# A change to a kernel

A Trainium2 kernel in raw Bass. Each change is traced through the code before it is run; then its result is given, and at the end why.

## The inputs

From the reference program:

~~~python
D_MODEL = 1024
BATCH = 1
SEQ = 512
DEPTH = 2
GRID_W = 64
CTX_LEN = 256
MLA_HEADS = 8
MLA_NOPE = 64
MLA_ROPE = 32
MLA_QK = MLA_NOPE + MLA_ROPE
MLA_V = 64
MLA_Q_RANK = 768
MLA_KV_RANK = 256
MLA_WIDTH = MLA_HEADS * MLA_V
MLA_SCALE = 1.0 / math.sqrt(MLA_QK)
NA_HEADS = 4
NA_HEAD_DIM = 64
NA_WIDTH = NA_HEADS * NA_HEAD_DIM
NA_WIN_R = 8
NA_WIN_C = 16
NA_SCALE = 1.0 / math.sqrt(NA_HEAD_DIM)
POOL_WINDOWS = (2, 4, 8, 16)
POOL_GROUPS = 4
POOL_GROUP_DIM = 64
POOL_WIDTH = POOL_GROUPS * POOL_GROUP_DIM
MIX_WIDTH = MLA_WIDTH + NA_WIDTH + POOL_WIDTH
IN_COLS = MLA_Q_RANK + MLA_KV_RANK + MLA_ROPE + 3 * NA_WIDTH + POOL_WIDTH
D_FF = 2816
N_MOD = 9
ROPE_BASE = 10000.0
Q_BLOCK = 128
EPS = 1e-6
kernel_name = "hybrid_mla_natten_pool_macaron_dit"
_drawn_inputs = setup_inputs
def setup_inputs(seed: int = 0) -> dict:
    key = jax.random.key(seed)
    ks = jax.random.split(key, 24)
    f32 = jnp.float32
    L = DEPTH
    def nrm(k, shape, s):
        return jax.random.normal(k, shape, f32) * s
    return {
        "x": nrm(ks[0], (BATCH, SEQ, D_MODEL), 1.0),
        "c": nrm(ks[1], (BATCH, D_MODEL), 1.0),
        "ctx": nrm(ks[2], (BATCH, CTX_LEN, D_MODEL), 1.0),
        "c_ctx": nrm(ks[3], (D_MODEL,), 1.0),
        "w_mod": nrm(ks[4], (L, D_MODEL, N_MOD * D_MODEL), 0.5 * D_MODEL ** -0.5),
        "b_mod": nrm(ks[5], (L, N_MOD * D_MODEL), 0.02),
        "w_ffn_gate": nrm(ks[6], (L, 2, D_MODEL, D_FF), D_MODEL ** -0.5),
        "w_ffn_up": nrm(ks[7], (L, 2, D_MODEL, D_FF), D_MODEL ** -0.5),
        "w_ffn_down": nrm(ks[8], (L, 2, D_FF, D_MODEL), D_FF ** -0.5),
        "w_in": nrm(ks[9], (L, D_MODEL, IN_COLS), D_MODEL ** -0.5),
        "g_cq": 1.0 + nrm(ks[10], (L, MLA_Q_RANK), 0.05),
        "w_q_up": nrm(ks[11], (L, MLA_Q_RANK, MLA_HEADS * MLA_QK), MLA_Q_RANK ** -0.5),
        "g_ckv": 1.0 + nrm(ks[12], (L, MLA_KV_RANK), 0.05),
        "w_kv_up": nrm(ks[13], (L, MLA_KV_RANK, MLA_HEADS * (MLA_NOPE + MLA_V)), MLA_KV_RANK ** -0.5),
        "g_mla_q": 1.0 + nrm(ks[14], (L, MLA_QK), 0.05),
        "g_mla_k": 1.0 + nrm(ks[15], (L, MLA_QK), 0.05),
        "g_na_q": 1.0 + nrm(ks[16], (L, NA_HEAD_DIM), 0.05),
        "g_na_k": 1.0 + nrm(ks[17], (L, NA_HEAD_DIM), 0.05),
        "na_rpb": nrm(ks[18], (L, NA_HEADS, 2 * NA_WIN_R - 1, 2 * NA_WIN_C - 1), 0.1),
        "w_pool": nrm(ks[19], (L, POOL_GROUPS, POOL_GROUP_DIM, POOL_GROUP_DIM), POOL_GROUP_DIM ** -0.5),
        "pool_scale": 1.0 + nrm(ks[20], (L, POOL_WIDTH), 0.05),
        "w_out": nrm(ks[21], (L, MIX_WIDTH, D_MODEL), MIX_WIDTH ** -0.5),
    }
def setup_inputs(seed=0):
    import zlib
    import numpy as np
    out = dict(_drawn_inputs(seed))
    spreads = {}
    factors = {'ctx': 3.042,
     'g_cq': 8.0,
     'g_ckv': 8.0,
     'g_mla_q': 8.0,
     'g_mla_k': 8.0,
     'g_na_q': 8.0,
     'g_na_k': 8.0,
     'na_rpb': 25.055,
     'pool_scale': 5.949}
    for name, (base, spread) in spreads.items():
        noise = np.random.default_rng([zlib.crc32(name.encode()), seed]).standard_normal(out[name].shape)
        drawn = base * np.exp(spread * noise) if base else spread * noise
        out[name] = __import__('jax').numpy.asarray(drawn.astype(out[name].dtype))
    for name, factor in factors.items():
        out[name] = (out[name] * factor).astype(out[name].dtype)
    return out
~~~

## The kernel

This version passes the check below. Parts that the changes do not touch are left out, as marked.

~~~python
from contextlib import ExitStack
import numpy as np
import concourse.bass as bass
from concourse import mybir
F32 = mybir.dt.float32
F32R = mybir.dt.float32r
ALU = mybir.AluOpType
ACT = mybir.ActivationFunctionType
AX_X = mybir.AxisListType.X
P = 128
D_MODEL = 1024
KD = D_MODEL // P
SEQ, CTX = 512, 256
# ... lines 14 to 17 left out
MLA_HEADS, NOPE, ROPE, V_DIM = 8, 64, 32, 64
QK = NOPE + ROPE
Q_RANK, KV_RANK = 768, 256
MLA_SCALE = QK ** -0.5
NA_HEADS, NA_DIM, WIN_R, WIN_C = 4, 64, 8, 16
# ... lines 23 to 28 left out
MOD_TILES = N_MOD * KD
# ... lines 30 to 37 left out
NEAR = [(0, 2), (0, 3), (1, 4), (2, 4)]
BIAS_FIRST = [0, 2 * P, 2 * P, 5 * P]
# ... lines 40 to 43 left out
POOLW = PAD + CTX + PAD + SEQ + PAD
# ... lines 45 to 62 left out
HALF_Q = MLA_HEADS // 2 * QK
KV_COLS = MLA_HEADS * (NOPE + V_DIM)
VN_PITCH = NA_WIDTH + ROPE
WREG = 2 * 2304
PIECES = [("qn", KD, 2560, NA_WIDTH, c * P, P) for c in range(2)] + [("kn", KD, 0, NA_WIDTH, c * P, P) for c in range(2)] + \
# ... lines 68 to 71 left out
T_P = len(MIX_TILES)
# ... lines 73 to 136 left out
def program(nc, x, c, ctx_in, c_ctx, w_mod, w_mod_rows, b_mod, w_gate, w_up, w_down, w_in, g_cq, w_q_up, g_ckv, w_kv_up,
            g_mla_q, g_mla_k, g_na_q, g_na_k, na_rpb, w_pool, pool_scale, w_out,
            k_ident, k_cos, k_sin, k_invcnt, out):
    with ExitStack() as ctx:
        def sem(name):
            return ctx.enter_context(nc.semaphore(name))
# ... lines 143 to 183 left out
        sqk = sb("sqk", [P, 2, MLA_HEADS * NOPE], F32, "scratch", 0)
        sg = sb("sg", [P, TOK], F32, "scratch", 0)
        sf = sb("sf", [P, TOK], F32, "scratch", 2 * TOK * 4)
        q_f = sb("q_f", [P, MLA_HEADS, TOK], F32, "harea", 0)
        x_grid = xT[:, :, 0:SEQ].rearrange("p k (g r c) -> p k r g c", g=COL_GROUPS, r=ROWS)
        k_f = sb("k_f", [P, MLA_HEADS, TOK], F32, "harea", KD * TOK * 4)
        q_st = sb("q_st", [P, 3, HALF_Q], F32, "harea", KD * TOK * 4)
        turned = sb("turned", [P, 2, MLA_HEADS // 2 * ROPE], F32, "harea", (KD * TOK + 3 * HALF_Q) * 4)
        k_st = sb("k_st", [P, 3, MLA_HEADS * QK], F32, "wring", hi_at + 2304 * 4)
# ... lines 193 to 201 left out
        v_both = sb("v_both", [P, TOK // P, MLA_HEADS, 2 * V_DIM], F32R, "sarea", 0)
# ... lines 203 to 214 left out
        prob = sb("prob", [P, 3, TOK], F32, "wring", 8 * TOK * 4)
        att_set = [[sb(n, [P, TOK], F32R, at, off * TOK * 4) for n, at, off in places]
                   for places in ((("qs_hi0", "sarea", 8), ("qs_lo0", "sarea", 9), ("ks_hi0", "sarea", 10),
                                   ("ks_lo0", "sarea", 11)),
                                  (("qs_hi1", "sarea", 12), ("qs_lo1", "sarea", 13), ("ks_hi1", "wring", 11),
                                   ("ks_lo1", "wring", 12)))]
        ident_r = sb("ident_r", [P, P], F32R)
        na_tt = sb("na_tt", [P, 2, BIAS_COLS], F32, "scratch", 0)
        na_lo = sb("na_lo", [P, 2, BIAS_COLS], F32R, "scratch", 0)
        na_hi = sb("na_hi", [P, 2, BIAS_COLS], F32R, "wring", 13 * TOK * 4)
        mod_raw = sb("mod_raw", [P, 2, D_MODEL], F32)
        cs_rows = sb("cs_rows", [P, 2, D_MODEL], F32)
        yp_f = sb("yp_f", [P, 2, TOK], F32, "mod_raw", 0)
        cos_t = sb("cos_t", [P, SEQ // P, ROPE], F32)
        sin_t = sb("sin_t", [P, SEQ // P, ROPE], F32)
        gain_r = sb("gain_r", [P, DEPTH, 2, ROPE], F32)
        turn = sb("turn", [P, 2, 2, SEQ // P, ROPE], F32, "mod_raw", 2 * TOK * 4)
        kr_t = sb("kr_t", [P, TOK // P, ROPE], F32)
        kr_n = sb("kr_n", [P, TOK // P, ROPE], F32)
        kr_tmp = sb("kr_tmp", [P, SEQ // P, ROPE], F32)
        u_stat = sb("u_stat", [P, 2, 4, MLA_HEADS], F32)
        c_stat = sb("c_stat", [P, 7, 8], F32)
        stat = sb("stat", [P, STATS, 2], F32)
        heads_rec = sb("heads_rec", [P, 2, SEQ // P + CTX // P, 2], F32)
        nstat = sb("nstat", [P, 2, TOK // P], F32)
        ident = sb("ident", [P, P], F32)
        ones = sb("ones", [P, P], F32)
        eps = sb("eps", [P, 1], F32)
        mod_first = sb("mod_first", [P, KD, START_MOD * P], F32, "sarea", 0)
        mod_rows = sb("mod_rows", [P, START_MOD // MOD_GROUP, MOD_GROUP * P], F32, "harea", KD * TOK * 4)
        crows = sb("crows", [P, P], F32, "scratch", 3 * TOK * 4)
        vrows = sb("vrows", [P, DEPTH, P], F32, "sarea", START_MOD * KD * P * 4)
        vecs = sb("vecs", [P, DEPTH, P], F32)
        vecs_half = sb("vecs_half", [P, DEPTH, P], F32)
        cs = sb("cs", [P, KD, 2], F32)
        mod = sb("mod", [P, DEPTH * MOD_TILES, 2], F32)
        mv = sb("mv", [P, 3, KD, 2], F32)
        pair = [ctx.enter_context(nc.psum_tensor(f"pair{i}", [P, 1024], F32)) for i in range(2)]
        pmid = ctx.enter_context(nc.psum_tensor("pmid", [P, 1024], F32))
        psum2 = ctx.enter_context(nc.psum_tensor("psum2", [P, 1024], F32))
        mod_row_ps = [x[0:2, a:a + MOD_GROUP * P] for x in (pmid, psum2) for a in (0, 512)]
        x_loaded, const_loaded = [sem(f"x_loaded{i}") for i in range(TOK // P)], sem("const_loaded")
        c_loaded, c_turned = sem("c_loaded"), sem("c_turned")
        vec_zero, vec_loaded = sem("vec_zero"), sem("vec_loaded")
        gain_scaled = sem("gain_scaled")
        const_set, cs_ready, vec_half_ready = sem("const_set"), sem("cs_ready"), sem("vec_half_ready")
        w_loaded = [sem("w_loaded0"), sem("w_loaded1")]
        w_hi_done, w_lo_done = sem("w_hi_done"), sem("w_lo_done")
        acc_done = sem("acc_done")
        acc_free = [sem("acc_free0"), sem("acc_free1")]
        mod_loaded, mod_step, cs_spread, cs_rows_done = sem("mod_loaded"), sem("mod_step"), sem("cs_spread"), sem("cs_rows_done")
        mod_first_loaded = [[sem(f"mod_first_loaded{i}{h}") for h in range(2)] for i in range(START_MOD // MOD_GROUP)]
        mod_done, mod_row_act, mod_row_dve = sem("mod_done"), sem("mod_row_act"), sem("mod_row_dve")
        mod_turned, mod_started = sem("mod_turned"), sem("mod_started")
        mv_ready = sem("mv_ready")
        gate_ready = sem("gate_ready")
        n_sq, n_acc, n_sum, n_std, n_rstd = (sem(f"n_{k}") for k in ("sq", "acc", "sum", "std", "rstd"))
        n_t, n_hi, n_lo = (sem(f"n_{k}") for k in ("t", "hi", "lo"))
        n_spread, n_whole, n_lo_pool = (sem(f"n_{k}") for k in ("spread", "whole", "lo_pool"))
        tail_done, tail_read = sem("tail_done"), sem("tail_read")
        s_hi_done = sem("s_hi_done")
        table_loaded, turn_ready = sem("table_loaded"), sem("turn_ready")
        inv_loaded = sem("inv_loaded")
        wp_zeroed, wp_done, wp_read = (sem(f"wp_{k}") for k in ("zeroed", "done", "read"))
        wp_hi_done, wp_lo_done = sem("wp_hi_done"), sem("wp_lo_done")
        pads_set, pool_step, pool_hi_done, pool_lo_done = (
            sem(n) for n in ("pads_set", "pool_step", "pool_hi_done", "pool_lo_done"))
        c_sq, c_added, c_hi, c_sum, c_read, c_root = (sem(f"c_{k}") for k in ("sq", "added", "hi", "sum", "read", "root"))
        u_sq, u_sum, u_std, u_rec, u_t = (sem(f"u_{k}") for k in ("sq", "sum", "std", "rec", "t"))
        k_summed, k_refined, v_done, v_free = sem("k_summed"), sem("k_refined"), sem("v_done"), sem("v_free")
        kr_out, kr_sq, kr_sum, kr_turn = (sem(f"kr_{k}") for k in ("out", "sq", "sum", "turn"))
# ... lines 286 to 292 stand in the diff
        bias_hi_done, bias_lo_done, ident_ready = sem("bias_hi_done"), sem("bias_lo_done"), sem("ident_ready")
        a_latent_t, a_latent_hi, a_latent_lo = (sem(f"a_latent_{k}") for k in ("t", "hi", "lo"))
        tt_loaded = [sem("tt_loaded0"), sem("tt_loaded1")]
        y_hi_done, y_lo_done, y_last_done = sem("y_hi_done"), sem("y_lo_done"), sem("y_last_done")
        s_lo_done = sem("s_lo_done")
        out_turned, out_copied, out_stored = (sem(f"out_{k}") for k in ("turned", "copied", "stored"))
        def load(eng, t, src, dst):
            if not (t.stride == 0 and t.const < 2):
                eng.wait_ge(w_lo_done, t.n(-1))
            eng.dma_start(dst, src).then_inc(w_loaded[t.odd], 16)
        def split_hi(eng, t, w, done, raw=w_raw):
            if w == 0:
                return
            if done is not None:
                eng.wait_ge(acc_done, done.n(1))
            eng.wait_ge(w_loaded[t.odd], t.half(1, 16))
            eng.activation(w_hi[:, t.odd, 0:w], raw[:, t.odd, 0:w], ACT.Copy).then_inc(w_hi_done, 1)
        def split_lo(eng, t, w, raw=w_raw):
            if w == 0:
                return
            eng.wait_ge(w_hi_done, t.n(1))
            eng.tensor_tensor(w_lo[:, t.odd, 0:w], raw[:, t.odd, 0:w], w_hi[:, t.odd, 0:w].bitcast(F32),
                              ALU.subtract).then_inc(w_lo_done, 1)
        def read_out(o):
            return o.half(1)
        def product(eng, t, o, chunks, lhs, rhs, cols, at=lambda a: a):
            products(eng, [(t, o, lhs)], chunks, rhs, cols, None, at)
        def products(eng, outs, chunks, rhs, cols, before_chunk=None, at=lambda a: a):
            for t, o, lhs in outs:
                if t is not None:
                    eng.wait_ge(w_hi_done, t.n(1))
                eng.wait_ge(acc_free[o.odd], o.half())
                for k in range(chunks):
                    if before_chunk:
                        before_chunk(k)
                    wh = lhs(k)[0]
                    for a, b in cols:
                        (rh, rl), dst = rhs(k, a, b), pair[o.odd][0:wh.shape[-1], at(a):at(a) + b - a]
                        eng.matmul(dst, wh, rl, start=k == 0, stop=False)
                        eng.matmul(dst, wh, rh, start=False, stop=False)
                if t is not None:
                    eng.wait_ge(w_lo_done, t.n(1))
                for k in range(chunks):
                    wl = lhs(k)[1]
                    for a, b in cols:
                        rh, dst = rhs(k, a, b)[0], pair[o.odd][0:wl.shape[-1], at(a):at(a) + b - a]
                        last = eng.matmul(dst, wl, rh, start=False, stop=k == chunks - 1)
                last.then_inc(acc_done, 1)
        def wtile(t, per=P):
            return lambda k: (w_hi[:, t.odd, k * per:(k + 1) * per], w_lo[:, t.odd, k * per:(k + 1) * per])
        def h_moving(k, a, b):
            return h_hi[:, k, a:b], h_lo[:, k, a:b]
        def q_cols(l):
            return PARTS if l < DEPTH - 1 else PARTS[:1]
        def q_width(l):
            return q_cols(l)[-1][1]
        def mix_cols(l, kind):
            return q_cols(l) if kind in ("pool", "wpool", "cq") else PARTS
        norms = []
        def norm_parts(q):
            return ((0, SEQ, 0), (SEQ, TOK, 1)) if norms[q]["w"] == TOK else ((0, SEQ // 2, 0), (SEQ // 2, SEQ, 0))
        def squares_at(q):
            return (KD + 2) * q - (2 if q else 0)
        def adds_at(q):
            return squares_at(q) + q
        def sums_at(q):
            return 2 * q
        def chunks_at(q):
            return 2 * KD * q
        def on_pool(i):
            q, p, k = i // (2 * KD), i // KD % 2, i % KD
# ... lines 364 to 472 left out
        def part_products(eng, o, chunks, lhs, rhs, a, b, before=None, done=None):
# ... lines 474 to 477 left out
        def part_product(eng, o, k, lhs, rhs, a, b, first, end, done):
            (wh, wl), (rh, rl), dst = lhs(k), rhs(k, a, b), pair[o.odd][:, a:b]
            eng.matmul(dst, wh, rh, start=first, stop=False)
# ... lines 481 to 542 left out
        def open_act(eng, q, tiles=None, rest=True):
# ... lines 544 to 566 left out
        def open_dve(eng, q, tiles=None, rest=True):
# ... lines 568 to 664 left out
        def mod_load(eng, l, v):
            if not (v.stride == 0 and v.const == PAIR_0):
                eng.wait_ge(mod_step, v.n(-PAIR_0) * PAIR_STEPS)
            src = w_mod_rows[l].rearrange("(t a p) k -> p t a k", p=P, a=2)[:, v.n(-l * MOD_TILES // 2), :, :]
            eng.dma_start(mod_raw[:, :, :], src).then_inc(mod_loaded, 16)
# ... lines 670 to 756 left out
        def ff_up_load(eng, inst, half, i):
            l, fi = divmod(inst, 2)
            for j, w in enumerate((w_gate, w_up)):
                t = Nth(i, 2, FF_T0[inst] + 30 * half + j)
                src = w[l, fi].rearrange("(k p) (f m) -> p k f m", p=P, m=P)
                load(eng, t, src[:, :, i + half * HALF, :], w_raw[:, t.odd, 0:KD * P].rearrange("p (k m) -> p k m", m=P))
        def ff_down_load(eng, inst, half, i):
            l, fi = divmod(inst, 2)
            for j in range(2):
                t = Nth(i, 2, FF_T0[inst] + 30 * half + 2 * HALF + j)
                src = w_down[l, fi].rearrange("(f p) (d m) -> p f d m", p=P, m=P)
                load(eng, t, src[:, half * HALF:(half + 1) * HALF, i * 2 + j, :],
# ... lines 769 to 960 left out
        def value_hi(eng, l, t):
            eng.wait_ge(v_done, TOK // P * l + t + 1)
            eng.wait_ge(c_read, C_READS * l + 3)
            eng.activation(token_values(0, t), value_heads(l, t), ACT.Copy, scale=c_stat[:, 3, t:t + 1]).then_inc(v_hi_done, 1)
        def value_lo(eng, l, t):
            eng.wait_ge(v_hi_done, TOK // P * l + t + 1)
            eng.scalar_tensor_tensor(token_values(1, t), value_heads(l, t), c_stat[:, 3, t:t + 1],
                                     token_values(0, t).bitcast(F32), ALU.mult, ALU.subtract).then_inc(v_free, 1)
        def unit_product(eng, l, u):
# ... lines 970 to 974 left out
            if kind == "k":
                latent_product(eng, t, pair[o.odd][:, 0:MLA_HEADS * NOPE], 0, NOPE).then_inc(acc_done, 1)
                return
            hi, lo = (cq_hi, cq_lo) if kind == "q" else (h_hi, h_lo)
            for k in range(chunks):
                ah, al = hi[:, k, t * P:(t + 1) * P], lo[:, k, t * P:(t + 1) * P]
# ... lines 981 to 987 left out
        def unit_turn(eng, l, u):
# ... lines 989 to 995 left out
            elif kind == "q":
                i = u - first_unit(l, "q")
                eng.wait_ge(q_turned, Q_UNITS[l] + i + 1)
                blocks = [q_st[:, i % 3, h * QK:(h + 1) * QK] for h in range(MLA_HEADS // 2)]
            else:
                eng.wait_ge(acc_free[o.odd], read_out(o))
                eng.wait_ge(k_staged, TOK // P * l + t + 1)
                blocks = [k_st[:, t % 3, h * QK:(h + 1) * QK] for h in range(MLA_HEADS)]
            for b in range(TURNS[kind]):
# ... lines 1005 to 1011 left out
                for m, src in enumerate(blocks[4 * b:4 * b + 4]):
                    last = eng.transpose(turn_bank(l, u, b)[0:src.shape[-1], m * P:(m + 1) * P], src, ident[:, :])
# ... lines 1014 to 1019 left out
        def mix_pe(eng, l):
# ... lines 1021 to 1055 left out
            cols = y_cols(l)
# ... lines 1057 to 1069 left out
        def y_cols(l):
            return q_cols(l)
        def wo_tile(j):
            return lambda k: (wo_hi[:, j, k * P:(k + 1) * P], wo_lo[:, j, k * P:(k + 1) * P])
        def mix_tile_load(eng, l, n):
            t = Nth(0, 1, MIX_T0[l] + n)
            if n >= T_P:
                kind, chunks, _, _, c0, m = PIECES[n - T_P]
# ... lines 1078 to 1081 left out
                if kind == "q":
                    i = n - T_P - PIECE_OF["q0"][0]
                    src = w_q_up[l].rearrange("(k p) n -> p k n", p=P)[:, :, i * m:(i + 1) * m]
                else:
                    col = {"qn": C_QN, "kn": C_KN, "vn": C_VN, "kr": C_KR - NA_WIDTH}[kind] + c0
                    src = w_in[l].rearrange("(k p) n -> p k n", p=P)[:, :, col:col + m]
                load(eng, t, src, w_raw[:, t.odd, 0:chunks * m].rearrange("p (k m) -> p k m", m=m))
# ... lines 1089 to 1091 left out
            src = w_in[l].rearrange("(k p) n -> p k n", p=P)[:, :, col:col + P]
            load(eng, t, src, w_raw[:, t.odd, 0:KD * P].rearrange("p (k m) -> p k m", m=P))
# ... lines 1094 to 1106 left out
        def wo_load(eng, l, t, raw=w_raw):
            d = t.n(-(MIX_T0[l] + T_WO))
            src = w_out[l].rearrange("(k p) (d m) -> p k d m", p=P, m=P)[:, :, d, :]
            load(eng, t, src, raw[:, t.odd, 0:KD * P].rearrange("p (k m) -> p k m", m=P))
        def mix_sp(eng, l):
# ... lines 1112 to 1124 left out
            w = y_cols(l)[-1][1]
            for j in range(2):
                eng.dma_start(na_tt[:, j, :], na_rpb[l, j]).then_inc(tt_loaded[j], 16)
            stack_na(eng, l, MLA_HEADS, w)
            for j in range(2):
                stack_na(eng, l, MLA_HEADS + 1 + j, w)
                eng.wait_ge(a_s, ATT_C0[l] + 4 * nb + (nb // 2) * j + SEQ // P)
                eng.dma_start(na_tt[:, j, :], na_rpb[l, 2 + j]).then_inc(tt_loaded[j], 16)
            stack_na(eng, l, MLA_HEADS + 3, w)
            eng.wait_ge(a_pv, (ATT_C0[l] + 4 * nb) // 2)
            for j in range(2):
                wo_load(eng, l, Nth(j, 1, MIX_T0[l] + T_WO), wo_first)
            eng.wait_ge(a_out, (ATT_C0[l] + 6 * nb) // 2)
# ... lines 1138 to 1140 left out
        def piece_views(l, p):
            _, chunks, off, pitch, c0, m = PIECES[p]
            t = Nth(0, 1, MIX_T0[l] + T_P + p)
            hi, lo = (x[:, off:off + chunks * pitch].rearrange("p (k m) -> p k m", k=chunks)[:, :, c0:c0 + m]
                      for x in (reg_hi, reg_lo))
            return t, w_raw[:, t.odd, 0:chunks * m].rearrange("p (k m) -> p k m", k=chunks), hi, lo
        def piece_hi(eng, l, p):
            t, raw, hi, _ = piece_views(l, p)
# ... lines 1149 to 1152 left out
            eng.activation(hi, raw, ACT.Copy).then_inc(w_hi_done, 1)
        def piece_lo(eng, l, p):
            t, raw, hi, lo = piece_views(l, p)
            eng.wait_ge(w_hi_done, t.n(1))
            eng.tensor_tensor(lo, raw, hi.bitcast(F32), ALU.subtract).then_inc(w_lo_done, 1)
# ... lines 1158 to 1166 left out
        def unit_heads(kind, o):
            if kind == "k":
                return pair[o.odd][:, 0:MLA_HEADS * NOPE].rearrange("p (h d) -> p h d", d=NOPE)
# ... lines 1170 to 1190 left out
        def mix_act(eng, l):
            t0 = MIX_T0[l]
            for n, (kind, c) in enumerate(MIX_ORDER):
# ... lines 1194 to 1200 left out
                if kind in ("cq", "ckv"):
                    o = outs[0]
                    i, added, w, acc_x, hi, _, gain = latent(l, kind, c)
# ... lines 1204 to 1211 left out
                    eng.activation(hi[:, c, 0:w], pair[o.odd][:, 0:w], ACT.Copy, scale=gain).then_inc(c_hi, 1)
# ... lines 1213 to 1270 left out
            w = y_cols(l)[-1][1]
# ... lines 1272 to 1281 left out
        def mix_dve(eng, l):
            t0 = MIX_T0[l]
            eng.wait_ge(gain_scaled, 4)
            for n, (kind, c) in enumerate(MIX_ORDER):
# ... lines 1286 to 1306 left out
                else:
                    o = outs[0]
                    i, added, w, acc_x, hi, lo, gain = latent(l, kind, c)
                    eng.wait_ge(c_hi, i + 1)
                    eng.scalar_tensor_tensor(lo[:, c, 0:w], pair[o.odd][:, 0:w], gain, hi[:, c, 0:w].bitcast(F32),
# ... lines 1312 to 1404 left out
            w, cols = y_cols(l)[-1][1], y_cols(l)
# ... lines 1406 to 1420 left out
        PARTS_TURNED = [0, 5 + 3 * 2 * (SEQ // P)]
        def turned_halves(eng, dst, src, table, h, part):
            view = lambda x: x.rearrange("p t (a h d) -> p t a h d", a=2, h=2)
            eng.tensor_tensor(view(dst)[:, :, :, h, :], view(src)[:, :, :, 1 - h, :], table(h), ALU.mult).then_inc(part, 1)
# ... lines 1425 to 1446 left out
                              gain_r[:, l, 1, :].unsqueeze(1).broadcast_to([P, CTX // P, ROPE]), ALU.mult).then_inc(q_part, 1)
            eng.wait_ge(q_part, part + 4)
            eng.tensor_tensor(kr_n[:, 0:n, :], kr_n[:, 0:n, :], kr_tmp[:, :, :], ALU.add).then_inc(q_part, 1)
            eng.wait_ge(q_part, part + 5)
            eng.wait_ge(c_root, l + 1)
            eng.tensor_tensor(kr_n[:, :, :], kr_n[:, :, :], c_stat[:, 2, 0:6].unsqueeze(2).broadcast_to([P, TOK // P, ROPE]),
                              ALU.mult).then_inc(kr_turn, 1)
        def turn_queries(eng, l):
            heads, part, first = MLA_HEADS // 2, PARTS_TURNED[l] + 5, first_unit(l, "q")
            for u, (kind, g, t) in enumerate(UNITS[l]):
                if kind != "q":
                    continue
                i, o = u - first, uo(l, u)
                src = q_st[:, i % 3, :].rearrange("p (h d) -> p h d", d=QK)[:, :, NOPE:]
                eng.wait_ge(acc_free[o.odd], read_out(o))
                if t * P >= SEQ:
                    eng.tensor_tensor(src, src, gain_r[:, l, 0, :].unsqueeze(1).broadcast_to([P, heads, ROPE]), ALU.mult)\
                       .then_inc(q_turned, 1)
                    continue
                if i:
                    eng.wait_ge(q_turned, Q_UNITS[l] + i)
                direct, crossed = (turned[:, m, :].rearrange("p (h d) -> p h d", d=ROPE) for m in range(2))
                eng.tensor_tensor(direct, src, turn[:, 0, 0, t, :].unsqueeze(1).broadcast_to([P, heads, ROPE]), ALU.mult)\
                   .then_inc(q_part, 1)
                table = turn[:, 0, 1, t, :].rearrange("p (a h d) -> p a h d", a=2, h=2)
                for h in range(2):
                    turned_halves(eng, crossed, src,
                                  lambda h: table[:, :, h, :].unsqueeze(1).broadcast_to([P, heads, 2, ROPE // 4]), h, q_part)
                part += 3
                eng.wait_ge(q_part, part)
                eng.tensor_tensor(src, direct, crossed, ALU.add).then_inc(q_turned, 1)
        def mix_pool(eng, l):
            done = pool_steps(l, 0)
            for c in range(2):
                if c == 0:
                    eng.wait_ge(acc_done, mo(l, "pool", 0).const)
                else:
                    eng.wait_ge(wp_done, 2 * l + 1)
                    eng.wait_ge(pool_lo_done, 2 * l + 1)
                for at in (0, PAD + CTX, 2 * PAD + CTX + SEQ):
                    eng.memset(pu[:, at:at + PAD], 0.0).then_inc(pads_set, 1)
                o = mo(l, "pool", c)
                eng.wait_ge(acc_free[o.odd], read_out(o))
                eng.wait_ge(pads_set, 3 * (2 * l + c + 1))
                begin = 0 if q_width(l) == TOK else PAD + CTX
                src, cur, lo, hi = pu, 0, begin, POOLW
                for reach in ((1, 1) if c == 0 else (1, 1, 2, 4)):
                    back, ahead = (1, 0) if src is pu else (reach, reach)
                    lo, hi = lo + back, hi - ahead
                    eng.tensor_tensor(ps[cur][:, lo:hi], src[:, lo - back:hi - back], src[:, lo + ahead:hi + ahead],
                                      ALU.add).then_inc(pool_step, 1)
                    done += 1
                    eng.wait_ge(pool_step, done)
                    src, cur = ps[cur], 1 - cur
                if l or c:
                    eng.wait_ge(wp_lo_done, 2 * l + c)
                eng.memset(wp_raw, 0.0).then_inc(wp_zeroed, 1)
                eng.wait_ge(wp_zeroed, 2 * l + c + 1)
                eng.wait_ge(inv_loaded, 16 * (2 * l + c + 1))
                a, b = begin + PAD, POOLW - PAD
                for g in range(2):
                    r = slice(g * 64, g * 64 + 64)
                    eng.tensor_tensor(ps[0][r, a:b], ps[g][r, a:b], inv_cnt[r, a:b], ALU.mult).then_inc(pool_step, 1)
                    done += 1
                eng.wait_ge(pool_step, done)
                eng.tensor_tensor(ps[0][:, a:b], ps[0][:, a:b], pu[:, a:b], ALU.subtract).then_inc(pool_step, 1)
                done += 1
            turn_tables(eng, l)
            turn_keys(eng, l)
            turn_queries(eng, l)
            attention_pool(eng, l)
# ... lines 1518 to 1524 stand in the diff
            j, q0 = c // per, (c % per) * P
            kind, i = ("mla", pair_n) if pair_n < 4 else ("na", pair_n - 4)
            return kind, i, j, q0, (((SEQ - P * near(kind, q0)[1], SEQ), PARTS[1]) if q0 < SEQ else PARTS[1:])
        def near(kind, q0):
            if q0 >= SEQ:
                return 0, 0
            first, end = NEAR[q0 // P] if kind == "na" else (0, SEQ // P)
            return first, end - first
        def moved(kind, q0, a):
            first, n = near(kind, q0)
            return first * P - (SEQ - n * P) if a < SEQ else 0
        def pair_at(l, c):
            return c // att_chunks(l)
        def second_heads(l, b):
            return sum(chunk_info(l, 2 * x)[2] for x in range(b))
        def n_chunks(l):
            return 6 * att_chunks(l)
        def att_group(l, c):
            kind, i, j, q0, _ = chunk_info(l, c)
            return (2 * i + j if kind == "mla" else MLA_HEADS + 2 * i + j), q0 == 0
        def group_first(l, g):
            per = att_chunks(l) // 2
            return g * per
        GROUPS = MLA_HEADS + NA_HEADS
        def na_rows(g):
            j = (g - MLA_HEADS) % 2
            return slice(j * NA_DIM, (j + 1) * NA_DIM), slice((1 - j) * NA_DIM, (2 - j) * NA_DIM)
        def splits(g, w=TOK):
            qh, ql, kh, kl = att_set[g % 2]
            if g < MLA_HEADS:
                return 2 * g, [(q_f[0:QK, g, 0:w], qh[0:QK, 0:w], ql[0:QK, 0:w]), (k_f[0:QK, g, :], kh[0:QK, :], kl[0:QK, :])]
            i, j = divmod(g - MLA_HEADS, 2)
            out = [(na_f[:, i + 2, :], kh[:, :], kl[:, :]), (na_f[:, i, 0:w], qh[:, 0:w], ql[:, 0:w])]
            if j == 0:
                values = vn_f[:, :, i * P:(i + 1) * P].rearrange("p k (j d) -> p k j d", j=2)
                out.append((values, vn_both[i][:, :, :, 0:NA_DIM], vn_both[i][:, :, :, NA_DIM:]))
            return 2 * g + (g > MLA_HEADS) + (g > MLA_HEADS + 2), out
        def stack_na(eng, l, g, w):
            qh, ql, kh, kl = att_set[g % 2]
            r, o = na_rows(g)
            first = ATT_SPLITS * l + splits(g)[0]
            eng.wait_ge(a_lo, first + 1)
            eng.dma_start(kh[o, :].bitcast(F32), kl[r, :].bitcast(F32)).then_inc(na_stacked, 16)
            eng.wait_ge(a_lo, first + 2)
            eng.dma_start(qh[o, 0:w].bitcast(F32), qh[r, 0:w].bitcast(F32)).then_inc(na_stacked, 16)
            eng.dma_start(ql[o, 0:w].bitcast(F32), ql[r, 0:w].bitcast(F32)).then_inc(na_stacked, 16)
        def biased(l, c):
            kind, _, _, q0, _ = chunk_info(l, c)
            return kind == "na" and q0 < SEQ
        def bias_tables(l, c):
            kind, i, j, _, _ = chunk_info(l, c)
            return 4 * l + 2 * i + j + 1
        def bias_at(l, s):
            nb = att_chunks(l)
            per = nb // 2
            return {nb + 3: (0, 0), 2 * nb + 3: (0, 1), 4 * nb + per + 2: (1, 0), 5 * nb + 2: (1, 1)}.get(s)
        def latent_parts(l, c):
            return sum(1 for layer in range(l + 1) for x in range(c if layer == l else n_chunks(layer))
                       if chunk_info(layer, x)[3] < SEQ)
        Y_ORDER = [0, 1, 6, 7, 2, 3, 4, 5]
        def y_split_at(l, s):
            (pair_n, at), per = divmod(s, att_chunks(l)), att_chunks(l) // 2
            return {(1, 7): [0], (2, 7): [1], (3, per + 1): [6], (3, per + 2): [7], (3, per + 3): [2],
                    (4, 7): [3], (5, 7): [4]}.get((pair_n, at), [])
        def y_done(l, k):
            return (ATT_C0[l] + (k + 1) * att_chunks(l)) // 2
        def y_src(k, w):
            return y_f[:, k, 0:w] if k < 6 else yp_f[:, k - 6, 0:w]
        def y_hi(eng, l, k):
            w = y_cols(l)[-1][1]
            eng.activation(h_hi[:, k, 0:w], y_src(k, w), ACT.Copy).then_inc(y_hi_done, 1)
        def wait_if(eng, semaphore, value):
            if value > 0:
                eng.wait_ge(semaphore, value)
        def attention_pe(eng, l):
            c0, n = ATT_C0[l], n_chunks(l)
# ... lines 1601 to 1605 left out
            for s in range(n + 4):
                if s == 2:
                    eng.wait_ge(v_free, TOK // P * (l + 1))
                if s < n:
                    kind, i, j, q0, keys = chunk_info(l, s)
                    g, new = att_group(l, s)
                    qh, ql, kh, kl = att_set[g % 2]
                    rows = slice(0, QK) if kind == "mla" else slice(0, 2 * NA_DIM)
                    if new:
                        eng.wait_ge(a_lo, ATT_SPLITS * l + splits(g)[0] + len(splits(g)[1]))
                        if kind == "na":
                            eng.wait_ge(na_stacked, 48 * (NA_HEADS * l + g - MLA_HEADS + 1))
                    wait_if(eng, a_exp, c0 + s - 1)
# ... lines 1619 to 1625 left out
                    if biased(l, s):
                        first, a = BIAS_FIRST[q0 // P], keys[0][0]
                        eng.wait_ge(bias_lo_done, bias_tables(l, s))
                        for table in (na_hi, na_lo):
                            last = eng.matmul(pair[s % 2][:, a:SEQ], ident_r[:, :], table[:, j, first:first + SEQ - a],
                                              start=False, stop=table is na_lo)
                    last.then_inc(a_s, 1)
                if 2 <= s < n + 2:
                    c = s - 2
                    keys = chunk_info(l, c)[4]
                    eng.wait_ge(a_exp, c0 + c + 1)
                    for a, b in keys:
# ... lines 1638 to 1640 left out
                        else:
                            wait_if(eng, a_ptl, c0 + c)
# ... lines 1643 to 1645 left out
                if s >= 4:
# ... lines 1647 to 1649 left out
                             for x in (q0, q0 + P)]
                    kc = sorted(set(tiles[0] + tiles[1]), key=lambda k: (k >= SEQ // P, not all(k in t for t in tiles), k))
                    if part == 0:
                        eng.wait_ge(a_ptl, c0 + 2 * b + 2)
                        wait_if(eng, a_out, c0 // 2 + b - 1)
                        if j:
                            eng.wait_ge(a_rsum, c0 + 2 * b + 2)
                            for h in range(2):
                                at = (b % 2) * 512 + (2 + h) * P
                                for head in (1, 0):
                                    rec, rows = heads_rec[:, pair_at(l, 2 * b) % 2, q0 // P + h, head:head + 1], 64 * (head + 1)
                                    eng.transpose(psum2[0:rows, at:at + P], rec.broadcast_to([P, rows]), ident[:, :])
                    vals = v_both[:, :, 2 * i + j, :] if kind == "mla" else vn_both[i][:, :, j, :]
                    both = psum2[:, (b % 2) * 512:(b % 2) * 512 + 2 * P].rearrange("p (c q) -> p c q", c=2)
                    for k in kc[:len(kc) // 2] if part == 0 else kc[len(kc) // 2:]:
                        c1, c2 = [h for h in range(2) if k in tiles[h]][0], [h for h in range(2) if k in tiles[h]][-1] + 1
                        dst, slots = both[:, c1:c2, :], slice(2 * (b % 2) + c1, 2 * (b % 2) + c2)
                        ph, pl = pt_hi[:, k, slots, :], pt_lo[:, k, slots, :]
                        first, end = k == kc[0], k == kc[-1]
                        if first:
                            eng.matmul(dst, vals[:, k, :], ph, start=True, stop=False)
                        last = eng.matmul(dst[0:V_DIM], vals[:, k, 0:V_DIM], pl, start=False, stop=False)
                        if not first:
                            last = eng.matmul(dst, vals[:, k, :], ph, start=False, stop=end)
                    if part:
                        last.then_inc(a_pv, 1)
        def attention_split_hi(eng, l, g, which=slice(None)):
            for src, hi, lo in splits(g, q_width(l))[1][which]:
                eng.activation(hi, src, ACT.Copy).then_inc(a_hi, 1)
        def attention_act(eng, l):
            c0, n = ATT_C0[l], n_chunks(l)
            eng.wait_ge(ev_dve, EV_DVE[l + 1])
            for s in range(n + 5):
                for k in y_split_at(l, s):
                    if k < 6:
                        eng.wait_ge(a_out, y_done(l, k))
                    y_hi(eng, l, k)
                if 2 <= s < n + 2:
                    c = s - 2
                    if c >= 4:
                        eng.wait_ge(a_pv, c0 // 2 + (c - 4) // 2 + 1)
                    kind, _, _, q0, keys = chunk_info(l, c)
                    for a, b in keys:
                        d = moved(kind, q0, a)
                        if a < SEQ:
                            eng.wait_ge(a_latent_t, latent_parts(l, c) + 1)
                        else:
                            eng.wait_ge(a_t, c0 + c + 1)
                        eng.activation(pt_hi[:, (a + d) // P:(b + d) // P, c % 4, :],
                                       pmid[:, a:b].rearrange("p (k q) -> p k q", q=P),
                                       ACT.Copy).then_inc(a_latent_hi if a < SEQ else a_pth, 1)
                if s >= 5 and s % 2 and s < n + 4:
                    b = (s - 5) // 2
                    kind, i, j, q0, _ = chunk_info(l, 2 * b)
                    r, other, bank = slice(j * 64, j * 64 + 64), slice(64 - j * 64, 128 - j * 64), (b % 2) * 512
                    eng.wait_ge(a_pv, c0 // 2 + b + 1)
                    eng.activation(y_f[r, i if kind == "mla" else 4 + i, q0:q0 + 2 * P], psum2[other, bank:bank + 2 * P],
                                   ACT.Copy).then_inc(a_copied, 1)
                if s < n:
                    kind, i, j, q0, keys = chunk_info(l, s)
                    a, b = keys[0][0], TOK
                    eng.wait_ge(a_max, c0 + s + 1)
                    wait_if(eng, a_t, c0 + s - 2)
                    eng.activation(prob[:, s % 3, a:b], pair[s % 2][:, a:b], ACT.Exp, bias=stat[:, s % STATS, 0:1], accum_out=stat[:, s % STATS, 1:2]).then_inc(a_exp, 1)
                if bias_at(l, s):
                    i, j = bias_at(l, s)
                    eng.wait_ge(tt_loaded[j], 16 * (2 * l + i + 1))
                    eng.activation(na_hi[:, j, :], na_tt[:, j, :], ACT.Copy).then_inc(bias_hi_done, 1)
                if n <= s < n + 2:
                    t = Nth(0, 1, MIX_T0[l] + T_WO + s - n)
                    eng.wait_ge(w_loaded[t.odd], t.half(1, 16))
# ... lines 1721 to 1743 stand in the diff
                    eng.wait_ge(bias_hi_done, 4 * l + 2 * i + j + 1)
                    eng.tensor_tensor(na_lo[:, j, :], na_tt[:, j, :], na_hi[:, j, :].bitcast(F32), ALU.subtract)\
                       .then_inc(bias_lo_done, 1)
                for k in y_split_at(l, s):
                    eng.wait_ge(y_hi_done, KD * l + Y_ORDER.index(k) + 1)
                    eng.tensor_tensor(h_lo[:, k, 0:w], y_src(k, w), h_hi[:, k, 0:w].bitcast(F32), ALU.subtract)\
                       .then_inc(y_lo_done, 1)
# ... lines 1751 to 1757 stand in the diff
            for s in range(n + 5):
                if s < n:
                    a, b = chunk_info(l, s)[4][0][0], TOK
                    eng.wait_ge(a_s, c0 + s + 1)
                    eng.tensor_reduce(stat[:, s % STATS, 0:1], pair[s % 2][:, a:b], AX_X, ALU.max, negate=True).then_inc(a_max, 1)
                if s >= 6 and s % 2 == 0:
                    b = (s - 6) // 2
                    kind, i, j, q0, _ = chunk_info(l, 2 * b)
                    r, bank = slice(j * 64, j * 64 + 64), (b % 2) * 512
                    y = y_f[r, i if kind == "mla" else 4 + i, q0:q0 + 2 * P]
                    eng.wait_ge(a_copied, c0 // 2 + b + 1)
                    if j == 0:
                        eng.tensor_tensor(y, y, psum2[r, bank:bank + 2 * P], ALU.add).then_inc(a_out, 1)
                    else:
                        eng.tensor_tensor(y, y, psum2[r, bank:bank + 2 * P], ALU.add).then_inc(a_added, 1)
                        eng.wait_ge(a_added, c0 // 4 + second_heads(l, b) + 1)
                        y = y_f[:, i if kind == "mla" else 4 + i, q0:q0 + 2 * P]
                        eng.tensor_tensor(y, y, psum2[:, bank + 2 * P:bank + 4 * P], ALU.mult).then_inc(a_out, 1)
                if 2 <= s < n + 2:
                    c = s - 2
                    kind, _, _, q0, keys = chunk_info(l, c)
                    for a, b in keys:
                        d = moved(kind, q0, a)
                        if a < SEQ:
                            eng.wait_ge(a_latent_hi, latent_parts(l, c) + 1)
                        else:
                            eng.wait_ge(a_pth, c0 + c + 1)
                        eng.tensor_tensor(pt_lo[:, (a + d) // P:(b + d) // P, c % 4, :],
                                          pmid[:, a:b].rearrange("p (k q) -> p k q", q=P),
                                          pt_hi[:, (a + d) // P:(b + d) // P, c % 4, :].bitcast(F32), ALU.subtract)\
                           .then_inc(a_latent_lo if a < SEQ else a_ptl, 1)
                if n + 1 <= s < n + 3:
                    t = Nth(0, 1, MIX_T0[l] + T_WO + s - n - 1)
                    eng.wait_ge(w_hi_done, t.n(1))
                    eng.tensor_tensor(wo_lo[:, s - n - 1, :], wo_first[:, t.odd, :], wo_hi[:, s - n - 1, :].bitcast(F32),
                                      ALU.subtract).then_inc(w_lo_done, 1)
                if 1 <= s <= n and s % 2 == 0:
                    c = s - 1
                    eng.wait_ge(a_exp, c0 + c + 1)
                    if c >= STATS:
                        eng.wait_ge(a_pv, c0 // 2 + (c - STATS) // 2 + 1)
                    two = slice((c - 1) % STATS, (c - 1) % STATS + 2)
                    _, _, j, q0, _ = chunk_info(l, c - 1)
                    eng.reciprocal(heads_rec[:, pair_at(l, c) % 2, q0 // P:q0 // P + 2, j:j + 1], stat[:, two, 1:2])\
                       .then_inc(a_rsum, 2)
        blocks = ["ff0", "mix0", "ff1", "ff2", "mix1", "ff3"]
        block = ctx.enter_context(nc.Block())
        def first_mod_load(eng, n):
            cols = slice(n * MOD_GROUP * P, (n + 1) * MOD_GROUP * P)
            for h in range(2):
                k = slice(h * KD // 2, (h + 1) * KD // 2)
                eng.dma_start(mod_first[:, k, cols], w_mod[0].rearrange("(k p) m -> p k m", p=P)[:, k, cols])\
                   .then_inc(mod_first_loaded[n][h], 16)
        @block.sync
        def _(sp):
            sp.dma_start(crows[0:KD, :], c.rearrange("a (k p) -> (a k) p", p=P)).then_inc(c_loaded, 16)
            sp.dma_start(crows[KD:2 * KD, :], c_ctx.rearrange("(k p) -> k p", p=P)).then_inc(c_loaded, 16)
            sp.dma_start(ident[:, :], k_ident).then_inc(const_loaded, 16)
            for tc in range(TOK // P):
                src = x[0, tc * P:(tc + 1) * P, :] if tc < SEQ // P else ctx_in[0, tc * P - SEQ:(tc + 1) * P - SEQ, :]
                sp.dma_start(x_rows[:, tc, :], src).then_inc(x_loaded[tc], 16)
            for n in MOD_ORDER[2:]:
                first_mod_load(sp, n)
            first_loads(sp, blocks[0])
            for dst, src in ((cos_t, k_cos), (sin_t, k_sin)):
                sp.dma_start(dst[:, :, :], src).then_inc(table_loaded, 16)
            for l in range(DEPTH):
                for which, v in enumerate((g_mla_q, g_mla_k)):
                    row = v[l, NOPE:QK]
                    sp.dma_start(gain_r[:, l, which, :], bass.AP(row.tensor, row.offset, [[0, P], [1, ROPE]]))\
                      .then_inc(table_loaded, 16)
# ... lines 1829 to 1839 left out
        def _(pool):
# ... lines 1841 to 1844 left out
            for l in range(DEPTH):
                for row, v in ((V_BMOD, b_mod), (V_GCQ, g_cq), (V_GCKV, g_ckv), (V_PSC, pool_scale)):
                    src = v[l].rearrange("(k p) -> k p", p=P)
                    pool.dma_start(vrows[row:row + src.shape[0], l, :], src).then_inc(vec_loaded, 16)
# ... lines 1849 to 1990 left out
def near_table(rpb):
    row, col = np.arange(ROWS), np.arange(COLS)
    table = np.full((DEPTH, NA_HEADS, ROWS, COLS, BIAS_COLS // P, ROWS, COLS), NEG, np.float32)
    for group in (0, 1, 3):
        first, end = NEAR[group]
        for c in range(COLS):
            q = group * COLS + c
            start = min(max(q - WIN_C // 2, 0), GRID_W - WIN_C)
            for k in range(start, start + WIN_C):
                tile = BIAS_FIRST[group] // P + k // COLS - first
# ... lines 2001 to 2017 left out
~~~

## The check

Each version is built for the chip and then run in the instruction-level simulator with its race detector on. The run must end, and the outputs must be finite and agree with the reference within bounds. A version can fail by a data race, a semaphore race, a deadlock, NaN or inf, wrong values, a read of memory that it has not written, or a refusal by the build. The simulator fills memory that was never written with NaN and refuses most reads of bytes that still belong to an earlier tile.

## Change 1, to the kernel above

~~~diff
--- before.py
+++ after.py
@@ -286,7 +286,7 @@
         q_part, q_turned, k_staged = sem("q_part"), sem("q_turned"), sem("k_staged")
         ev_dve, ev_act = sem("ev_dve"), sem("ev_act")
         w_loaded_pool = sem("w_loaded_pool")
-        a_hi, a_lo, v_hi_done = sem("a_hi"), sem("a_lo"), sem("v_hi_done")
+        a_hi, a_hi_pool, a_lo, v_hi_done = sem("a_hi"), sem("a_hi_pool"), sem("a_lo"), sem("v_hi_done")
         a_s, a_max, a_exp, a_rsum, a_copied, a_t, a_pth, a_ptl, a_pv, a_out = (
             sem(f"a_{k}") for k in ("s", "max", "exp", "rsum", "copied", "t", "pth", "ptl", "pv", "out"))
         a_added, na_stacked = sem("a_added"), sem("na_stacked")
@@ -1518,7 +1518,7 @@
         def att_chunks(l):
             return 12 if l < DEPTH - 1 else 8
         ATT_C0 = [0, 6 * 12]
-        ATT_SPLITS = 26
+        ATT_SPLITS, POOL_SPLITS = 26, 2 * (MLA_HEADS - 1)
         def chunk_info(l, c):
             pair_n, c = divmod(c, att_chunks(l))
             per = att_chunks(l) // 2
@@ -1721,23 +1721,30 @@
                     eng.activation(wo_hi[:, s - n, :], wo_first[:, t.odd, :], ACT.Copy).then_inc(w_hi_done, 1)
                 for delay in range(3):
                     g, new = att_group(l, s - delay) if 0 <= s - delay < n else (0, False)
-                    if new and g + 1 < GROUPS:
+                    if new and MLA_HEADS <= g + 1 < GROUPS:
                         if delay == 0:
                             eng.wait_ge(a_s, c0 + s)
                         attention_split_hi(eng, l, g + 1, slice(delay, delay + 1))
         def attention_pool(eng, l):
-            n, w = n_chunks(l), y_cols(l)[-1][1]
+            n, w, c0 = n_chunks(l), y_cols(l)[-1][1], ATT_C0[l]
             def split(g):
                 first, operands = splits(g, w)
                 for m, (src, hi, lo) in enumerate(operands):
                     if g == 0 and m == 1:
                         continue
-                    eng.wait_ge(a_hi, ATT_SPLITS * l + first + m + 1)
+                    if 0 < g < MLA_HEADS:
+                        eng.tensor_copy(hi, src).then_inc(a_hi_pool, 1)
+                        eng.wait_ge(a_hi_pool, POOL_SPLITS * l + first - 2 + m + 1)
+                    else:
+                        here = first + m if g == 0 else first - POOL_SPLITS + m
+                        eng.wait_ge(a_hi, (ATT_SPLITS - POOL_SPLITS) * l + here + 1)
                     eng.tensor_tensor(lo, src, hi.bitcast(F32), ALU.subtract).then_inc(a_lo, 1)
             split(0)
             for s in range(n):
                 g, new = att_group(l, s)
                 if new and g + 1 < GROUPS:
+                    if g + 1 < MLA_HEADS:
+                        eng.wait_ge(a_s, c0 + max(s, 1))
                     split(g + 1)
                 if bias_at(l, s):
                     i, j = bias_at(l, s)
@@ -1751,7 +1758,7 @@
         def attention_dve(eng, l):
             c0, n = ATT_C0[l], n_chunks(l)
             src, hi, lo = splits(0)[1][1]
-            eng.wait_ge(a_hi, ATT_SPLITS * l + 2)
+            eng.wait_ge(a_hi, (ATT_SPLITS - POOL_SPLITS) * l + 2)
             eng.tensor_tensor(lo, src, hi.bitcast(F32), ALU.subtract).then_inc(a_lo, 1)
             for t in VALUES_AT[1]:
                 value_lo(eng, l, t)
~~~

### Trace

1. Hunks in order.
 - 286: new semaphore `a_hi_pool`.
 - 1518: `POOL_SPLITS = 2 * (MLA_HEADS - 1)` = 14.
 - 1721, ACT: in this loop `attention_split_hi` now runs only for groups 8..11.
 - 1721, Pool: `split(g)` for g = 1..7 does `tensor_copy(hi, src)` into the `att_set` hi tiles from `q_f`/`k_f`, then subtracts. The `a_hi` targets are renumbered, and the s loop gains a wait on `a_s`.
 - 1751, DVE: the `a_hi` target for group 0 changes from 26l+2 to 12l+2.

2. Does the `a_hi` arithmetic agree with its increments? `splits` gives first = 2g for g < 8. For g = 8, 9, 10, 11 it gives 16, 19, 21, 24, with 3, 2, 3, 2 operands. The total is 26. ACT now makes 2 increments for group 0 and 10 for the neighbourhood groups, 12 in all, which equals 26-14. For g=8, m=0, `here` = 16-14 = 2 and the wait is 12l+3, the third increment. For g=11, m=1, `here` = 24-14+1 = 11 and the wait is 12l+12, the last one. For layer 1, group 0, the Pool waits for 13 and DVE for 14. The counts agree.

3. Does `a_hi_pool` agree? For g=1, m=0 the target is 14l+2-2+0+1 = 14l+1, right after the first copy. For g=4, m=1 it is 14l+8. For g=7, m=1 it is 14l+14-2+1+1 = 14l+14. Only the Pool increments this semaphore, and it waits between the copy and the subtract that reads `hi`. The Trainium skill's GPSIMD page says consecutive Pool instructions are no barrier between cores; the wait covers that read in any case.

4. Did `a_lo` change meaning? Its order was 26 per layer and still is. `stack_na` and `attention_pe` use `ATT_SPLITS * l + splits(g)[0] + ...`, unchanged. DVE makes one increment (group 0, m=1). Could the Pool's group 1 increments stand in for it? The Pool waits `a_s >= c0 + 1` first. PE's score 0 waits `a_lo >= 26l + 2`, which needs both the Pool's and DVE's group 0 increments. No substitution is possible.

5. Can the Pool's new copy overwrite tiles PE still reads? Group g+1 uses set (g+1)%2, last used by group g-1. Layer 0 has per = 6.
 - At s=6 (g=1), `split(2)` writes set 0, and the wait is `a_s >= 6`. Scores 0..5 are group 0, all complete.
 - At s=18 (g=3), `split(4)` waits for 18, and group 2 holds chunks 12..17.
 - At s=36 (g=6), `split(7)` waits for 36, and group 5 holds 30..35.
 - Layer 1 has per = 4 and c0 = 72. At s=4 the wait is 76 and covers group 0's four chunks.

 PE matmuls complete in order and `a_s` is on the last matmul of a score, so the reads are finished. The Pool's own reads of the old `hi` precede its `a_lo` increment, which PE waited for.

6. The first trip, s=0: `split(1)` writes set 1 in `sarea` 12, 13 and `wring` 11, 12. These bytes earlier held weight splits or staging. The old writer was ACT, after `ev_dve` and after `a_max`. The new order is `a_s >= c0 + 1`. Score 0 follows all of PE's projection matmuls and transposes in its queue. It also follows DVE's group 0 subtract, which stands after DVE's mixing work and is counted in `a_lo`. ACT's hi writes of weights were consumed by PE. With `max(s, 1)` the layer 0 wait is 1 rather than 0, and the layer 1 wait is 73 rather than 72. Exact early tenants of `wring` are in lines left out, so this rests on that chain.

7. Are `q_f[:, 1]` and `k_f[:, 1]` complete when the Pool reads them without ACT's `ev_dve` wait? `unit_turn` puts four heads in one bank: `blocks[4 * b:4 * b + 4]` goes to `turn_bank(l, u, b)`. Head 1 thus shares its banks with head 0, whose splits had to follow evacuation of every token tile of that bank. The evacuation code is left out; if one instruction moves a bank, heads 1..3 are covered with head 0. Heads 4..7 are read from s=18 (layer 1: s=12). By then PE has passed `wait_if(eng, a_exp, c0 + s - 1)`, so ACT has passed its `ev_dve` wait and all its own evacuations, and DVE has produced maxima. Those reads are ordered.

8. Do later writes into the same bytes overtake the Pool's reads? If `h_hi` lies over `q_f`, `y_hi` for k=6 at (3, per+1) and k=7 at (3, per+2) are the close ones. ACT at s = 3nb+per+2 has already done the exp of 3nb+per+1, whose score follows the `a_lo` for group 7. The Pool's read of head 7 precedes that `a_lo`. For k=6 the preceding exp is of chunk 3nb+per, group 7 itself, so `split(6)` is long done. The Pool's low-part writes follow its own `a_lo`-counted reads, and PE's progress confirms them.

9. Does ACT's neighbourhood split stay ordered with the Pool's copies? At g=7, s=42, ACT waits `a_s >= 42` and writes set 0, which group 6 (36..41) used. The Pool wrote that hi tile and finished reading it before score 36. The first `delay == 0` wait is still reached, since `new` with g+1=8 holds there. Nothing else on ACT depended on the removed waits for g < 7: each iteration's exp waits for `a_max` itself.

10. Is there a cycle? At s=0 the Pool waits for score 0, which needs group 0 splits: `split(0)` comes before the loop and DVE's subtract before its own loop. At s=6 the Pool waits for score 5, needing only groups up to 0. Group 2's scores start at chunk 12, after `split(2)` at s=6. The Pool's first blocking work in between is the bias low part at s=15 and the y low part at s=19. `split(3)` is issued at s=12, before both, and `split(4)` at s=18, before s=19. ACT reaches its y split for s=19 after `a_out` of pair 0, which DVE posts at s=16. In layer 1, (1,7) is s=15, while `split(4)` is at s=12. No cycle appears.

11. Is the Pool copy legal and numerically equal? The source is F32 SBUF, `[0:96, w]`, and the destination is F32R SBUF with the same partitions and no PSUM. The Pool already writes F32R in its subtract, so an output of that type is in use. The low part is computed from the stored `hi`, so any rounding is compensated provided the F32R write rounds. The Trainium skill does not say how the Pool rounds F32R. Widths match: `w` from `y_cols` equals `q_width`, 768 then 512.

12. Weighing: no count is off, no cycle appears, and the set reuse is ordered. The riskiest new access is the Pool's group 1 copy at s=0, reading `q_f`/`k_f` and writing set 1. `eng.wait_ge(a_s, c0 + max(s, 1))` closes it. The residue is in the omitted evacuation lines and in F32R rounding on the Pool. The forecast is a pass.

Verdict before the run: it passes the check (chance of passing: 83 in 100).

### Result

The version passed the check.

## Why change 1 passed

A near version failed with a data race:

~~~text
RaceCondition: Single-core race (core 0)
WRITE(qs_hi1_108) without proper synchronization with prior op READ(ck_hi_84) which is PE instruction #4587, but this WRITE is only synchronized with PE instructions through #4571.
Prior Instruction I-4754 :  PE Matmult out=[dt.float32@pair0_set+512:[[1024, 128], [1, 512]]] in=[dt.float32r@reg_lo_55_set+64:[[4608, 128], [128, 8], [1, 64]], dt.float32r@ck_hi_84_set:[[1536, 128], [1, 128]]] start_tensor_calc=False stop_tensor_calc=False tile_size=(128, 128) tile_position=(0, 0) 
Current Instruction I-1306 :  PL TensorCopy out=[dt.float32r@qs_hi1_108_set:[[768, 96], [1, 768]]] in=[dt.float32@q_f_77_set+768:[[6144, 96], [1, 768]]]  update:S[a_hi_pool]++1
~~~

From that version to this one:

~~~diff
--- before.py
+++ after.py
@@ -1745,5 +1745,5 @@
                 if new and g + 1 < GROUPS:
                     if g + 1 < MLA_HEADS:
-                        wait_if(eng, a_s, c0 + s)
+                        eng.wait_ge(a_s, c0 + max(s, 1))
                     split(g + 1)
                 if bias_at(l, s):
~~~

The weakest place is the Pool's first new copy, `split(1)` at s=0, which writes set 1. The near message shows that the `qs_hi1` bytes overlap `ck_hi`, which PE was still reading as the 128-column stationary operand of a matmul with `reg_lo` (8 x 64 columns, moving) into `pair0`, likely a value product of the latent.

In the near version `wait_if(eng, a_s, c0 + s)` has value 0 in layer 0, so no wait is emitted. The copy was ordered only through PE #4571, while the read was #4587. In layer 1 the value is 72, which layer 0's 72 scores already meet, so that wait is also empty for the new layer (not run separately).

`eng.wait_ge(a_s, c0 + max(s, 1))` asks for 1 and 73, the layer's first score. PE matmuls complete in program order (Trainium skill, TensorE page), and the increment sits on the last matmul of score 0. The latent's reads are therefore over, provided they are issued before that score; those lines are left out, and the clean run agrees.

Before the change ACT wrote this tile after its exp of s=0, behind `eng.wait_ge(a_max, c0 + s + 1)`. That order covered the zero-valued `a_s` wait, and the Pool did not inherit it.

The trace in hindsight. The forecast was right. Step 6 decided it: it set 1 against 0 and 73 against 72, and rested the order on score 0 following PE's earlier work.

Step 6 has one incomplete phrase: "These bytes earlier held weight splits or staging". By the message the `qs_hi1` bytes held `ck_hi`, the latent's high part, with PE as the late reader.

The counts in steps 2, 3, 5, 9 and 10 recount correctly.

Steps 6 and 7 rested on left-out lines (the area map and the evacuations), and step 8 on a supposed overlay of `h_hi` on `q_f`. The pass settles steps 6 and 7 for the simulator, along with step 11's doubt about F32R on the Pool; the Pool's rounding on a chip stays open.

To carry over. When writes move to another engine, list what the old engine had already waited for at the first trip, and check that a semaphore target of `c0 + s` at s=0 demands something of the current layer.
